# A change to a kernel

A Trainium2 kernel in raw Bass for eight cores. Each change is traced through the code before it is run; then its result is given, and at the end why.

## The inputs

From the reference program:

~~~python
D_MODEL = 1024
BATCH = 1
SEQ = 512
DEPTH = 1
MEM_LEN = 256
EPS = 1e-6
M_HEADS = 4
M_INNER = 2 * D_MODEL
M_HD = M_INNER // M_HEADS
M_CONV = 4
M_CHUNK = 128
A_HEADS = 8
A_QK = D_MODEL // 16
A_V = 2 * A_QK
A_WIDTH = A_HEADS * A_V
Q_BLOCK = 128
X_HEADS = 4
X_HD = D_MODEL // X_HEADS
X_WIDTH = X_HEADS * X_HD
REL_BUCKETS = 32
REL_MAX_DIST = 128
D_FF = 2816
N_BRANCH = 3
IN_SIZES = [M_INNER, M_INNER, M_HEADS, M_HEADS,
            A_HEADS * 2 * A_QK, A_HEADS * 2 * A_QK, A_WIDTH,
            X_WIDTH, N_BRANCH * D_MODEL]
IN_WIDTH = sum(IN_SIZES)
IN_SPLITS = [int(s) for s in np.cumsum(IN_SIZES)[:-1]]
kernel_name = 'hybrid_mlstm_diffattn_xattn_block'
~~~

The reference program's inputs, by name, type and shape, before any split over the cores:

~~~text
x: float32 [1, 512, 1024]
mem: float32 [1, 256, 1024]
positions: int32 [512]
rel_bias: float32 [32, 8]
ffn1_norm: float32 [1, 1024]
ffn1_w_gu: float32 [1, 1024, 5632]
ffn1_w_down: float32 [1, 2816, 1024]
mix_norm: float32 [1, 1024]
mem_norm: float32 [1, 1024]
w_in: float32 [1, 1024, 11272]
b_if: float32 [1, 8]
b_gate: float32 [1, 3072]
m_conv_w: float32 [1, 4, 2048]
m_conv_b: float32 [1, 2048]
m_wq: float32 [1, 4, 512, 512]
m_wk: float32 [1, 4, 512, 512]
m_wv: float32 [1, 4, 512, 512]
m_head_norm: float32 [1, 2048]
a_lam_q1: float32 [1, 64]
a_lam_k1: float32 [1, 64]
a_lam_q2: float32 [1, 64]
a_lam_k2: float32 [1, 64]
a_head_norm: float32 [1, 1024]
w_mem_kv: float32 [1, 1024, 2048]
w_branch_m: float32 [1, 2048, 1024]
w_branch_a: float32 [1, 1024, 1024]
w_branch_x: float32 [1, 1024, 1024]
w_out: float32 [1, 1024, 1024]
ffn2_norm: float32 [1, 1024]
ffn2_w_gu: float32 [1, 1024, 5632]
ffn2_w_down: float32 [1, 2816, 1024]
final_norm: float32 [1024]
~~~

## The kernel

This version passes the check below. Parts that the changes do not touch are left out, as marked.

~~~python
from contextlib import ExitStack
import numpy as np
import concourse.bass as bass
from concourse import mybir
F32 = mybir.dt.float32
F32R = mybir.dt.float32r
BF16 = mybir.dt.bfloat16
I32 = mybir.dt.int32
ALU = mybir.AluOpType
ACT = mybir.ActivationFunctionType
AX = mybir.AxisListType
CORES = 8
P = 128
S = 512
Q = S // CORES
OWN = slice(S - Q, S)
D = 1024
KD = D // P
NT = S // P
F = 2816
KF = F // P
COLS = 256
EPS = 1e-6
KB = 1024
MEM = 256
MT = MEM // P
M_HEADS = 4
M_INNER = 2 * D
M_HD = M_INNER // M_HEADS
MK = M_HD // P
XM = M_HEADS * MK
A_HEADS = 8
A_QK = 64
X_HEADS = 4
X_HD = D // X_HEADS
BUCKETS = 32
LAM_INIT = 0.2
M_SCALE = M_HD ** -0.5
A_SCALE = A_QK ** -0.5
X_SCALE = X_HD ** -0.5
HIDE = -1e30
KEYS4 = S // 4
QSTEP = 16
BSTEPS = Q // QSTEP
HALF = D // 2
C_XM, C_O, C_IF = 0, M_INNER, 2 * M_INNER
C_QA = C_IF + 2 * M_HEADS
C_KA, C_VA, C_QX, C_G = C_QA + D, C_QA + 2 * D, C_QA + 3 * D, C_QA + 4 * D
F_ROW = 32
GU = F // COLS
PARTS = ((0, 4), (4, 8), (8, GU))
LAST = len(PARTS) - 1
AHEAD = 2
HI_SLOTS = 3
def fill_blocks(h):
    if h + 1 < M_HEADS:
        return ("xm", 2 * (h + 1)), ("xm", 2 * (h + 1) + 1)
    return (("va", 0), ("va", 1)) if h + 1 == M_HEADS else (("va", 2), ("va", 3))
def next_fill(h):
    return fill_blocks(h + 1)[0] if h + 1 < M_HEADS else ("va", 2)
def fill_shape(name):
    return name, ("w_xm" if name[0] == "xm" else "w_va"), name[1], KD, COLS, True
def side_blocks(h):
    if h < 3:
        return [(("g", h, c), "w_g", 4 * h + c, 2, D, False) for c in range(4)]
    return [(("qa", c), "w_qa", c, 2, D, False) for c in range(4)]
def weight_blocks():
    order = []
    def split(name, tensor, index, kts=KD, cols=COLS):
        order.append((name, tensor, index, kts, cols, True))
    def plain(name, tensor, index, kts, cols):
        order.append((name, tensor, index, kts, cols, False))
    split(("gate1", 0), "gu1", 0)
# ... lines 74 to 98 left out
        order.extend(side_blocks(h))
        order.append(fill_shape(f1))
    plain(("wv", M_HEADS - 1), "wv", M_HEADS - 1, MK, M_HD)
    for name in fill_blocks(M_HEADS):
        order.append(fill_shape(name))
    for c in range(4):
        split(("ka", c), "w_ka", c)
        for b in range(2):
            plain(("bm", 2 * c + b), "w_bm", 2 * c + b, 2, D)
    for name in ("bx", "ba", "out"):
        for c in range(4):
            plain((name, c), f"w_{name}", c, 2, D)
    for i in range(GU + 2):
        if i < GU:
            for kh in range(2):
                plain(("gu2", i, kh), "gu2", 2 * i + kh, 4, 2 * COLS)
# ... lines 115 to 117 left out
BLOCKS = weight_blocks()
NUMBER = {b[0]: n for n, b in enumerate(BLOCKS)}
SPLIT = [n for n, b in enumerate(BLOCKS) if b[5]]
SPLIT_NO = {n: i for i, n in enumerate(SPLIT)}
HALVED = [b[0] for b in BLOCKS if b[0][0] in ("down1", "xm", "va", "ka")]
HALF_NO = {name: i for i, name in enumerate(HALVED)}
SLOTS = ([(144 + 8 * i, None) for i in range(4)] + [(136, ("up1", 3))]
         + [(120, ("xm", 2)), (128, ("xm", 2))]
         + [(16 + 8 * i, ("ka", 3)) for i in range(4)] + [(176 + 8 * i, ("ka", 3)) for i in range(3)]
         + [(48, ("bx", 3)), (56, ("bx", 3))])
def ring():
    held = [-1 if gate is None else NUMBER[gate] for _, gate in SLOTS]
    loads = [0] * len(SLOTS)
    out = []
    for n in range(len(BLOCKS)):
        slot = min((s for s in range(len(SLOTS)) if held[s] < n), key=lambda s: held[s])
        loads[slot] += 1
        out.append((slot, loads[slot], held[slot]))
        held[slot] = n
    return out
RING = ring()
TURNS = ["qx"]
# ... lines 140 to 142 left out
TURN = {n: i for i, n in enumerate(TURNS)}
ROWS = [n for n in TURNS if n[0] != "y"]
ROW = {n: i for i, n in enumerate(ROWS)}
PAR = {}
# ... lines 147 to 151 left out
PAR_COLS = _col
C_IDENT, C_FOLD, C_MASK = 0, P, 2 * P
CONST_COLS = 2 * P + Q
def build(nc, t):
    with ExitStack() as ctx:
        build_in(nc, t, ctx)
def build_in(nc, t, ctx):
    def sem(name):
        return ctx.enter_context(nc.semaphore(name))
    base = -(-nc.sbuf_base // 64) * 64
    def at(name, kb, shape, dtype=F32):
        return nc.alloc_sbuf_tensor_at(name, shape, dtype, offset=base + int(kb * KB))
    xT = at("xT", 0, [P, KD, S])
    h_hl = at("h_hl", 16, [P, 2, KD, S], F32R)
# ... lines 166 to 205 left out
    g_sig = at("g_sig", 0, [P, 3, HALF])
    ym = at("ym", 6, [P, XM, Q])
    q_x = at("q_x", 10, [P, KD, Q])
    yx = at("yx", 12, [P, KD, Q])
# ... lines 210 to 229 left out
    pv_f = at("pv_f", 103, [P, MK, Q])
    qa_bd = at("qa_bd", 104, [P, A_HEADS, P])
    o_f = at("o_f", 108, [P, COLS])
    y_t = at("y_t", 109, [P, COLS])
    junk = at("junk", 110, [P, COLS], BF16)
    va = at("va", 48, [P, NT, D])
    bias_sb = [at(f"bias_sb{i}", 64.0625 + 2 * i, [P, S]) for i in range(4)]
    probs = [at(f"probs{i}", 72.125 + 2 * i, [P, S]) for i in range(2)]
    a_T = [at(f"a_T{i}", 76.125 + i, [P, NT, Q]) for i in range(2)]
    a_mix = [at(f"a_mix{i}", 78.125 + 0.25 * i, [P, Q]) for i in range(2)]
    ka = [at(f"ka{i}", 80.125 + 2 * i, [P, S]) for i in range(4)]
    o_sq = at("o_sq", 88.125, [P, A_HEADS, Q])
    ya = at("ya", 90.125, [P, A_HEADS, Q])
    merged = at("merged", 96, [P, HALF])
    m_t = at("m_t", 98, [P, HALF])
    mg = at("mg", 100, [P, KD, Q])
    n_f = at("n_f", 102, [P, KD, Q])
    act2_T = at("act2_T", 104, [P, KF, Q])
    gs2 = [at(f"gs2_{i}", 109.5 + 0.5 * i, [P, P]) for i in range(2)]
    act2 = [at(f"act2_{i}", 110.5 + 0.5 * i, [P, P]) for i in range(2)]
    fin_gain = at("fin_gain", 92.125, [P, HALF])
    y_out = at("y_out", 88.125, [P, HALF])
    w_raw = [at(f"w_raw{i}", kb, [P, 2048]) for i, (kb, _) in enumerate(SLOTS)]
    w_lo = [at(f"w_lo{i}", kb, [P, 2048], F32R) for i, (kb, _) in enumerate(SLOTS)]
    w_hi = [at(f"w_hi{i}", 176 + 8 * i, [P, 2048], F32R) for i in range(HI_SLOTS)]
    ident = cst[:, C_IDENT:C_IDENT + P]
    fold = cst[:, C_FOLD:C_FOLD + P]
    stack = cst[:, C_FOLD:C_FOLD + Q]
    mask = cst[:, C_MASK:C_MASK + Q]
    bias_dram = nc.dram_tensor("bias_dram", [A_HEADS * 4, Q, KEYS4], F32, kind="Internal").ap()
    pair = [ctx.enter_context(nc.psum_tensor(f"pair{i}", [P, 2, S], F32)) for i in range(4)]
    def bank(b):
        return pair[b // 2][:, b % 2, :]
    def turned(b, tiles=MK):
        return bank(b)[:, 0:tiles * Q].rearrange("p (k q) -> p k q", q=Q)
    def pcol(name, k=0, n=1):
        return par[:, PAR[name][0] + k:PAR[name][0] + k + n]
    def half_rows(half):
        return slice(half * Q, (half + 1) * Q)
    def quarter(n):
        return slice(n * COLS, (n + 1) * COLS)
    raw_loaded = [sem(f"raw_loaded{i}") for i in range(len(SLOTS))]
    hi_made, lo_made, block_done, half_done = sem("hi_made"), sem("lo_made"), sem("block_done"), sem("half_done")
# ... lines 273 to 297 left out
    zeros_made, va_made, ka_made = sem("zeros_made"), sem("va_made"), sem("ka_made")
    a_scored, a_shifted, a_exp, a_mixed = sem("a_scored"), sem("a_shifted"), sem("a_exp"), sem("a_mixed")
    a_turned, a_T_made, a_out = sem("a_turned"), sem("a_T_made"), sem("a_out")
    a_sq_made, a_summed, a_r_made, ya_made = sem("a_sq_made"), sem("a_summed"), sem("a_r_made"), sem("ya_made")
    x_scored, x_max, x_exp, x_mixed = sem("x_scored"), sem("x_max"), sem("x_exp"), sem("x_mixed")
    x_turned, x_T_made, x_out, yx_made = sem("x_turned"), sem("x_T_made"), sem("x_out"), sem("yx_made")
# ... lines 304 to 311 left out
    def done(engine, name):
        engine.wait_ge(block_done, NUMBER[name] + 1)
    def tile_done(engine, name, j):
        if j == 0:
            engine.wait_ge(half_done, HALF_NO[name] + 1)
        else:
            done(engine, name)
    @block.sync
    def _(sp):
        for g in range(4):
            sp.dma_start(xT[:, 2 * g:2 * g + 2, :], t["xT"][:, 2 * g:2 * g + 2, :]).then_inc(x_loaded[g], 16)
        for n, (name, tensor, index, kts, cols, _) in enumerate(BLOCKS):
            slot, _, old = RING[n]
            if old >= 0:
                sp.wait_ge(block_done, old + 1)
            sp.dma_start(w_raw[slot][:, 0:kts * cols].rearrange("p (k c) -> p k c", c=cols), t[tensor][index])\
                .then_inc(raw_loaded[slot], 16)
        out_rows = t["out"].rearrange("q (j h c) -> h q j c", h=2, c=P)
        sp.wait_ge(out_made, 1)
# ... lines 331 to 335 left out
    def _(pool):
        pool.dma_start(pos_i[:, :], t["pos"]).then_inc(pos_loaded, 16)
        pool.dma_start(rb[:, :], t["rb"]).then_inc(pos_loaded, 16)
        pool.memset(ones[:, :], 1.0).then_inc(consts_made, 1)
        pool.memset(eps_c[:, :], EPS).then_inc(consts_made, 1)
        pool.memset(lamc[0:A_QK, :], 1.0).then_inc(consts_made, 1)
        pool.wait_ge(h_ready, KD)
        pool.dma_start(mem_f[:, :, :], t["memT"]).then_inc(mem_loaded, 16)
        for i in range(BSTEPS):
            pool.wait_ge(bias_made, i + 1)
            for j in range(4):
                pool.dma_start(bias_dram[:, i * QSTEP + 4 * j:i * QSTEP + 4 * j + 4, :],
                               bias_out[j * 32:(j + 1) * 32, :].rearrange("p (q c) -> p q c", q=4))\
                    .then_inc(bias_stored, 16)
        pool.wait_ge(bias_stored, 64 * BSTEPS)
        pool.wait_ge(xo_made, 1)
        pool.wait_ge(h_ready, 2 * KD)
        pool.wait_ge(h_own_made, 1)
        for half in range(2):
            pool.dma_start(g_sig[half_rows(half), :, :].rearrange("q b c -> q (b c)"),
                           t["b_gate"][half:half + 1, :].to_broadcast([Q, 3 * HALF])).then_inc(bg_loaded, 16)
        pool.memset(qa_bd[:, :, :], 0.0).then_inc(zeros_made, 1)
        pool.wait_ge(pv_ready, M_HEADS)
        for e in range(A_HEADS):
            if e >= 4:
                pool.wait_ge(a_shifted, e - 3)
            for half in range(2):
                pool.dma_start(bias_sb[e % 4][half_rows(half), :].rearrange("q (k c) -> q k c", k=4),
                               bias_dram[4 * e:4 * e + 4, :, :].rearrange("k q c -> q k c"))\
                    .then_inc(bias_loaded[e % 4], 16)
        pool.wait_ge(x_turned, 1)
        for half in range(2):
            pool.dma_start(fin_gain[half_rows(half), :], t["fin_gain"][half:half + 1, :].to_broadcast([Q, HALF]))\
                .then_inc(fin_loaded, 16)
        pool.wait_ge(fin_loaded, 32)
        pool.wait_ge(bg_loaded, 32)
    @block.scalar
    def _(act):
        a = nc.scalar
        chain = [0]
        def link(ins):
            chain[0] += 1
            ins.then_inc(chain_a, 1)
            act.wait_ge(chain_a, chain[0])
        def hi(n):
            kts, cols = BLOCKS[n][3:5]
            slot, loads, _ = RING[n]
            i = SPLIT_NO[n]
            act.wait_ge(raw_loaded[slot], 16 * loads)
            if i >= HI_SLOTS:
                act.wait_ge(block_done, SPLIT[i - HI_SLOTS] + 1)
            a.activation(w_hi[i % HI_SLOTS][:, 0:kts * cols], w_raw[slot][:, 0:kts * cols], ACT.Copy)\
                .then_inc(hi_made, 1)
        def ahead(name):
            hi(SPLIT[SPLIT_NO[NUMBER[name]] + AHEAD])
        def hi_of(name):
            hi(NUMBER[name])
        def ln_table():
            link(a.activation(smalls[:, 49:50], eps_c[:, 0:1], ACT.Ln))
        def rsqrt_mean(ready, count, out, ln, src, n, made):
            ln_table()
            act.wait_ge(ready, count)
            link(a.activation(ln, src, ACT.Ln, bias=eps_c[:, 0:1], scale=1.0 / n))
            a.activation(out, ln, ACT.Exp, scale=-0.5).then_inc(made, 1)
# ... lines 400 to 403 left out
        for g in range(4):
            act.wait_ge(x_loaded[g], 16)
            a.activation(sq[:, 2 * g:2 * g + 2, :], xT[:, 2 * g:2 * g + 2, :], ACT.Square).then_inc(sq_made, 1)
        hi(0)
        rsqrt_mean(sum_ready, 1, rinv[:, :], lnv[:, :], bank(4), D, r_made)
        for k in range(KD):
            act.wait_ge(h_f_made, k + 1)
            a.activation(h_hl[:, 0, k, :], act_f[:, k % 2, :], ACT.Copy).then_inc(h_hi_made, 1)
        hi(1)
        def bias_step(i):
            act.wait_ge(bias_summed, i + 1)
            if i:
                act.wait_ge(bias_stored, 64 * i)
            a.activation(bias_out[:, :], bank(7), ACT.Identity, bias=rb_base).then_inc(bias_made, 1)
        def mem_kv(c):
            done(act, ("mem", c))
            src = bank(c % 2).rearrange("p (j n) -> p j n", j=2)
            if c < 4:
                dst = k_x[:, 2 * c:2 * c + 2, :]
            else:
                dst = v_x[:, :, (c - 4) * COLS:(c - 3) * COLS]
            a.activation(dst, src, ACT.Copy).then_inc(mem_kv_made, 1)
        def gate_act(i):
            done(act, ("gate1", i))
            if i:
                act.wait_ge(act_made, i)
            a.activation(gate_s[:, :, :], pair[0][:, :, :], ACT.Silu).then_inc(gate_made, 1)
        ahead(("gate1", 0))
        gate_act(0)
        for p, (lo, hi_) in enumerate(PARTS):
            for i in range(lo, hi_):
# ... lines 435 to 442 left out
                if i == 1:
                    act.wait_ge(mem_loaded, 16)
                    a.activation(mem_sq[:, :, :], mem_f[:, :, :], ACT.Square).then_inc(mem_sq_made, 1)
                if i == 2:
                    rsqrt_mean(mem_summed, 1, rinv[:, 0:MEM], lnv[:, 0:MEM], bank(5)[:, 0:MEM], D, mem_r_made)
# ... lines 448 to 479 left out
        def rows(name, src):
            i = ROW[name]
            if i >= 2:
                act.wait_ge(tok_turned, TURN[ROWS[i - 2]] + 1)
            a.activation(tok[i % 2][:, 0:src.shape[1]], src, ACT.Copy).then_inc(tok_made, 1)
        def tap3(x):
            h, e = divmod(x, MK)
            act.wait_ge(xm_made, x + 1)
            a.activation(xc[h % 2][:, e, :], xm_f[h % 2][:, e, 3:3 + S], ACT.Identity, bias=pcol("m_conv_b", x),
                         scale=pcol("m_conv_w", 16 * 3 + x)).then_inc(tap_made, 1)
        def silu(x):
            h, e = divmod(x, MK)
            act.wait_ge(conv_made, x + 1)
            a.activation(xc[h % 2][:, e, :], xc[h % 2][:, e, :], ACT.Silu).then_inc(silu_made, 1)
        def va_copy(c, j):
            tile_done(act, ("va", c), j)
            a.activation(va[:, 2 * j:2 * j + 2, c * COLS:(c + 1) * COLS],
                         bank(j).rearrange("p (s n) -> p s n", s=2), ACT.Copy).then_inc(va_made, 1)
        def token_major(h, st):
            act.wait_ge(xt_turned, NT * h + st + 1)
            a.activation(xm_tok[:, st, :], bank(2), ACT.Copy).then_inc(xt_made, 1)
# ... lines 501 to 533 left out
        def head_sq(h):
            done(act, ("wv", h))
            act.wait_ge(den_made, h + 1)
            a.activation(junk[:, :], bank(3)[:, 0:COLS], ACT.Square, scale=smalls[:, 36:37],
                         accum_out=smalls[:, 40:41]).then_inc(y_sq_made, 1)
        def head_rms(h):
            act.wait_ge(y_folded, h + 1)
            link(a.activation(smalls[:, 41:42], bank(7)[:, 386:387], ACT.Ln, bias=eps_c[:, 0:1], scale=1.0 / M_HD))
            a.activation(smalls[:, 42:43], smalls[:, 41:42], ACT.Exp, scale=-0.5).then_inc(rms_made, 1)
        for h in range(M_HEADS):
# ... lines 544 to 546 left out
            def after_tile(f, j):
                if more:
                    tap3(x0 + 2 * f + j)
                else:
                    va_copy(f, j)
# ... lines 552 to 573 left out
            if h < 3:
                act.wait_ge(g_added, h + 1)
                a.activation(g_sig[:, h, :], g_sig[:, h, :], ACT.Sigmoid).then_inc(g_sig_made, 1)
            else:
                done(act, ("qa", 3))
# ... lines 579 to 585 left out
            if more:
                silu(x0 + 3)
        def ka_copy(e):
            tile_done(act, ("ka", e // 2), e % 2)
            if e >= 4:
                act.wait_ge(a_scored, e - 3)
            a.activation(ka[e % 4][:, :], bank(e % 2), ACT.Copy).then_inc(ka_made, 1)
        def exps(e):
            act.wait_ge(a_shifted, e + 1)
            a.activation(probs[e % 2][:, :], probs[e % 2][:, :], ACT.Exp, bias=smalls[:, 8 + e % 2:9 + e % 2],
                         scale=A_SCALE, accum_out=smalls[:, 10 + e % 2:11 + e % 2]).then_inc(a_exp, 1)
        def a_copy(e):
            act.wait_ge(a_turned, e + 1)
            a.activation(a_T[e % 2][:, :, :], turned(6 + e % 2), ACT.Copy).then_inc(a_T_made, 1)
        def a_square(n):
            act.wait_ge(a_out, 4 * n + 4)
            a.activation(o_sq[:, 4 * n:4 * n + 4, :].rearrange("p h q -> p (h q)"), bank(2 - n)[:, 0:COLS], ACT.Square)\
                .then_inc(a_sq_made, 1)
        def a_rms(n):
            flat = o_sq[:, 4 * n:4 * n + 4, :].rearrange("p h q -> p (h q)")
            act.wait_ge(a_summed, n + 1)
            link(a.activation(flat, bank(4 + 2 * n)[:, 0:COLS], ACT.Ln, bias=eps_c[:, 0:1], scale=1.0 / P))
            a.activation(flat, flat, ACT.Exp, scale=-0.5).then_inc(a_r_made, 1)
# ... lines 609 to 613 left out
        hi_of(("ka", 0))
        va_copy(3, 0)
        va_copy(3, 1)
        hi_of(("ka", 1))
        ka_copy(0)
        ka_copy(1)
        exps(0)
        exps(1)
        hi_of(("ka", 2))
        ka_copy(2)
        ka_copy(3)
        a_copy(0)
        a_copy(1)
        hi_of(("ka", 3))
        exps(2)
        exps(3)
        ka_copy(4)
        a_copy(2)
        a_copy(3)
        ka_copy(5)
# ... lines 634 to 647 left out
        def mg_copy(n):
            act.wait_ge(mg_turned, n + 1)
            a.activation(mg[:, 4 * n:4 * n + 4, :], turned(6 + n), ACT.Copy).then_inc(mg_made, 1)
        def rms(first, out, made):
            for n in range(2):
                act.wait_ge(x2_made, first + n + 1)
                a.activation(m_t[:, quarter(n)], xo[:, quarter(n)], ACT.Square,
                             accum_out=smalls[:, 43 + n:44 + n]).then_inc(x2_sq_made, 1)
            ln_table()
            act.wait_ge(x2_folded, first // 2 + 1)
            link(a.activation(smalls[:, 45:46], bank(7)[:, 386:387], ACT.Ln, bias=eps_c[:, 0:1], scale=1.0 / D))
            a.activation(out, smalls[:, 45:46], ACT.Exp, scale=-0.5).then_inc(made, 1)
# ... lines 660 to 663 left out
        def act2_copy(i):
            act.wait_ge(act2_turned, i + 1)
            a.activation(act2_T[:, 2 * i:2 * i + 2, :], turned(2 + i % 2, 2), ACT.Copy).then_inc(act2_ready, 1)
        for i in range(GU + 1):
            if i < GU:
# ... lines 669 to 677 left out
    def _(dve):
        v = nc.vector
        chain = [0]
        def link(ins):
            chain[0] += 1
            ins.then_inc(chain_d, 1)
            dve.wait_ge(chain_d, chain[0])
        def lo(n):
            kts, cols = BLOCKS[n][3:5]
            slot, i = RING[n][0], SPLIT_NO[n]
            dve.wait_ge(hi_made, i + 1)
            w = slice(0, kts * cols)
            v.tensor_tensor(w_lo[slot][:, w], w_raw[slot][:, w], w_hi[i % HI_SLOTS][:, w].bitcast(F32), ALU.subtract)\
                .then_inc(lo_made, 1)
        def ahead(name):
            lo(SPLIT[SPLIT_NO[NUMBER[name]] + AHEAD])
        def lo_of(name):
            lo(NUMBER[name])
        def cols_bc(cols, tiles):
            return cols.unsqueeze(2).to_broadcast([P, tiles, Q])
        def positions():
# ... lines 699 to 732 left out
        def bias_step(i):
            if i >= 2:
                dve.wait_ge(bias_summed, i - 1)
            v.tensor_tensor(past[i % 2][:, :, :],
                            pq_s[:, i * QSTEP:(i + 1) * QSTEP].unsqueeze(2).to_broadcast([P, QSTEP, KEYS4]),
                            pk_s[:, :].unsqueeze(1).to_broadcast([P, QSTEP, KEYS4]), ALU.is_ge).then_inc(past_made, 1)
        def norm_all(gain, ready, k0, k1, base):
            def h_f(k):
                if k - k0 >= 2:
                    dve.wait_ge(ready, base + k - 1)
                elif k == k0 and base + k0:
                    dve.wait_ge(*((ready, base + k0) if k0 else (act_ready, GU)))
                v.scalar_tensor_tensor(out=act_f[:, k % 2, :], in0=xT[:, k, :], scalar=pcol(gain, k), in1=rinv[:, :],
                                       op0=ALU.mult, op1=ALU.mult).then_inc(h_f_made, 1)
# ... lines 747 to 809 left out
        def xm_copy(x):
            h, e = divmod(x, MK)
            tile_done(dve, ("xm", x // 2), x % 2)
            v.tensor_tensor(xm_f[h % 2][:, e, 3:3 + S], bank(x % 2), valid[:, :], ALU.mult).then_inc(xm_made, 1)
        def taps(x):
            h, e = divmod(x, MK)
            dve.wait_ge(tap_made, x + 1)
            for tap in range(3):
                ins = v.scalar_tensor_tensor(out=xc[h % 2][:, e, :], in0=xm_f[h % 2][:, e, tap:tap + S],
                                             scalar=pcol("m_conv_w", 16 * tap + x), in1=xc[h % 2][:, e, :],
                                             op0=ALU.mult, op1=ALU.add)
                if tap < 2:
                    link(ins)
            ins.then_inc(conv_made, 1)
        def turned_copy(name, dst, b=7, tiles=MK):
            dve.wait_ge(tok_turned, TURN[name] + 1)
            v.tensor_copy(dst, turned(b, tiles)).then_inc(fm_made, 1)
# ... lines 827 to 830 left out
        link(v.scalar_tensor_tensor(out=g_a[:, :], in0=g_f[:, :], scalar=0.0, in1=g_a[:, :], op0=ALU.min,
                                    op1=ALU.subtract))
# ... lines 833 to 880 left out
        def pv_copy(h):
            dve.wait_ge(pv_ready, h + 1)
            v.tensor_copy(pv_f[:, :, :], bank(6)[:, COLS:].rearrange("p (s q) -> p s q", q=Q)).then_inc(pv_made, 1)
            den, d = bank(7)[:, 384:385], smalls[:, 38:39]
            link(v.scalar_tensor_tensor(out=d, in0=den, scalar=-1.0, in1=em_c[:, h:h + 1], op0=ALU.mult, op1=ALU.max))
            link(v.tensor_tensor(d, den, d, ALU.max))
            v.reciprocal(smalls[:, 36:37], d).then_inc(den_made, 1)
        def y_tok(h):
            dve.wait_ge(o_made, h + 1)
            dve.wait_ge(rms_made, h + 1)
            rr = smalls[:, 37:38]
            link(v.tensor_tensor(rr, smalls[:, 36:37], smalls[:, 42:43], ALU.mult))
            v.scalar_tensor_tensor(out=y_t[:, :], in0=bank(3)[:, 0:COLS], scalar=rr, in1=o_f[:, :], op0=ALU.mult,
                                   op1=ALU.mult).then_inc(y_tok_made, 1)
        def y_m(h):
            dve.wait_ge(tok_turned, TURN[f"y{h}"] + 1)
            v.tensor_tensor(ym[:, MK * h:MK * (h + 1), :], turned(7), cols_bc(pcol("m_head_norm", MK * h, MK), MK),
                            ALU.mult).then_inc(fm_made, 1)
        for h in range(M_HEADS):
# ... lines 900 to 917 left out
            if h < 3:
                if h == 0:
                    dve.wait_ge(bg_loaded, 32)
                done(dve, ("g", h, 3))
                v.tensor_tensor(g_sig[:, h, :], bank(4), g_sig[:, h, :], ALU.add).then_inc(g_added, 1)
            lo_of(next_fill(h))
            if more:
# ... lines 925 to 934 left out
        def shift(e):
            dve.wait_ge(a_scored, e + 1)
            dve.wait_ge(bias_loaded[e % 4], 32 * (e // 4 + 1))
            if e >= 2:
                dve.wait_ge(a_turned, e - 1)
            top = smalls[:, 12 + e % 2:13 + e % 2]
            link(v.tensor_tensor_reduce(probs[e % 2][:, :], bank(4 + e % 2), bias_sb[e % 4][:, :], 1.0, HIDE * 10,
                                        ALU.add, ALU.max, top))
            v.tensor_scalar(smalls[:, 8 + e % 2:9 + e % 2], top, -A_SCALE, None, ALU.mult).then_inc(a_shifted, 1)
        def mix(e):
            dve.wait_ge(a_exp, e + 1)
            r = smalls[:, 14 + e % 2:15 + e % 2]
            link(v.reciprocal(r, smalls[:, 10 + e % 2:11 + e % 2]))
            link(v.tensor_tensor(r, r, lamc[:, :], ALU.mult))
            v.tensor_scalar(a_mix[e % 2][:, :], stack, r, None, ALU.mult).then_inc(a_mixed, 1)
        def a_norm(n):
            r = slice(4 * n, 4 * n + 4)
            dve.wait_ge(a_r_made, n + 1)
            link(v.tensor_tensor(ya[:, r, :], turned(2 - n), o_sq[:, r, :], ALU.mult))
            v.tensor_tensor(ya[:, r, :], ya[:, r, :], cols_bc(par[:, PAR_COLS + 4 * n:PAR_COLS + 4 * n + 4], 4),
                            ALU.mult).then_inc(ya_made, 1)
        pv_copy(M_HEADS - 1)
        lo_of(("va", 3))
        y_tok(M_HEADS - 1)
        lo_of(("ka", 0))
# ... lines 960 to 984 left out
            mix(e)
        dve.wait_ge(g_sig_made, 3)
        done(dve, ("bm", 7))
        v.tensor_tensor(merged[:, :], bank(3), g_sig[:, 0, :], ALU.mult).then_inc(bm_used, 1)
        a_norm(0)
        done(dve, ("bx", 3))
        link(v.tensor_tensor(m_t[:, :], bank(0), g_sig[:, 2, :], ALU.mult))
        dve.wait_ge(bm_used, 1)
        v.tensor_tensor(merged[:, :], merged[:, :], m_t[:, :], ALU.add).then_inc(bx_used, 1)
        a_norm(1)
        done(dve, ("ba", 3))
        dve.wait_ge(bx_used, 1)
        for n in range(2):
            c = quarter(n)
            link(v.tensor_tensor(m_t[:, c], bank(5)[:, c], g_sig[:, 1, c], ALU.mult))
            v.tensor_tensor(merged[:, c], merged[:, c], m_t[:, c], ALU.add).then_inc(merged_made, 1)
        done(dve, ("out", 3))
        for n in range(2):
# ... lines 1003 to 1027 left out
    def _(pe):
        mm = nc.tensor.matmul
        def take(name):
            n = NUMBER[name]
            kts, cols = BLOCKS[n][3:5]
            slot, i = RING[n][0], SPLIT_NO[n]
            pe.wait_ge(lo_made, i + 1)
            return (w_hi[i % HI_SLOTS][:, 0:kts * cols].rearrange("p (k c) -> p k c", c=cols),
                    w_lo[slot][:, 0:kts * cols].rearrange("p (k c) -> p k c", c=cols))
        def product(out, wh, wl, xh, xl, first, last):
            mm(out, wh, xh, start=first, stop=False)
            mm(out, wh, xl, start=False, stop=False)
            return mm(out, wl, xh, start=False, stop=last)
        def own(name, out, x, k0=0, first=True, last=True):
            n = NUMBER[name]
            kts, cols = BLOCKS[n][3:5]
            slot, loads, _ = RING[n]
            pe.wait_ge(raw_loaded[slot], 16 * loads)
            w = w_raw[slot][:, 0:kts * cols].rearrange("p (k h c) -> p k h c", k=kts, h=2)
            for k in range(kts):
                for half in range(2):
                    ins = mm(out[half_rows(half), :], x(k0 + k), w[:, k, half, :], start=first and k == 0,
                             stop=last and k == kts - 1, tile_position=(0, half * Q))
            ins.then_inc(block_done, 1)
        def h_tile(k):
            return h_own[:, k, :]
        def turn(name):
            n = TURN[name]
            if name[0] == "y":
                pe.wait_ge(y_tok_made, int(name[1]) + 1)
                src = y_t
            else:
                pe.wait_ge(tok_made, ROW[name] + 1)
                src = tok[ROW[name] % 2]
            if n:
                pe.wait_ge(fm_made, n)
            for j in range(4 if name in ("qx", "qa") else 2):
                ins = nc.tensor.transpose(bank(7)[:, j * P:(j + 1) * P], src[:, j * P:(j + 1) * P], ident)
            ins.then_inc(tok_turned, 1)
        def all_tokens(name, outs, x_hl, ready=None):
            wh, wl = take(name)
            kts = BLOCKS[NUMBER[name]][3]
            for k in range(kts):
                if ready:
                    pe.wait_ge(ready[0], ready[1] + k + 1)
                for j, out in enumerate(outs):
                    c = slice(j * P, (j + 1) * P)
                    ins = product(out, wh[:, k, c], wl[:, k, c], x_hl[:, 0, k, :], x_hl[:, 1, k, :], k == 0,
                                  k == kts - 1)
            ins.then_inc(block_done, 1)
        def tile_of(name, j, out, x_hl):
            wh, wl = take(name)
            kts = BLOCKS[NUMBER[name]][3]
            c = slice(j * P, (j + 1) * P)
            for k in range(kts):
                ins = product(out, wh[:, k, c], wl[:, k, c], x_hl[:, 0, k, :], x_hl[:, 1, k, :], k == 0, k == kts - 1)
            ins.then_inc(block_done if j else half_done, 1)
        def mem_block(c):
            if c < 2:
# ... lines 1087 to 1111 left out
        def bias_step(i):
            pe.wait_ge(past_made, i + 1)
            if i:
                pe.wait_ge(bias_made, i)
            for j in range(4):
                for part in range(3):
                    ins = mm(bank(7)[j * 32:(j + 1) * 32, :], step_b[part][:, :],
                             past[i % 2][:, 4 * j:4 * j + 4, :].rearrange("p q c -> p (q c)"), start=part == 0,
                             stop=part == 2, tile_position=(0, 32 * j))
            ins.then_inc(bias_summed, 1)
        def gate_block(i):
            if i:
                pe.wait_ge(gate_made, i)
            all_tokens(("gate1", i), [pair[0][:, j, :] for j in range(2)], h_hl, (h_ready, 0) if i == 0 else None)
        def mix_sum(m):
            if m == 0:
                pe.wait_ge(act_made, GU)
            pe.wait_ge(mix_sq_made, m + 1)
            mm(bank(2), ones[:, :], sqb[m % 2][:, :], start=m == 0, stop=m == KD - 1).then_inc(mix_summed, 1)
# ... lines 1131 to 1170 left out
        def xm_tile(x):
            if x < 2:
                pe.wait_ge(mem_kv_made, 8)
            else:
                pe.wait_ge(xm_made, x - 1)
            tile_of(("xm", x // 2), x % 2, bank(x % 2), h_hl)
        def va_tile(c, j):
            if c:
                pe.wait_ge(va_made, 2 * (c - 1) + j + 1)
            else:
                pe.wait_ge(xm_made, XM - 1 + j)
            wh, wl = take(("va", c))
            for st in (2 * j, 2 * j + 1):
                out = bank(j)[:, st % 2 * COLS:(st % 2 + 1) * COLS]
                r = slice(st * P, (st + 1) * P)
                for k in range(KD):
                    ins = product(out, h_hl[:, 0, k, r], h_hl[:, 1, k, r], wh[:, k, :], wl[:, k, :], k == 0, k == KD - 1)
            ins.then_inc(block_done if j else half_done, 1)
# ... lines 1189 to 1237 left out
        def token_major(h, st):
            n = NT * h + st
            if n:
                pe.wait_ge(xt_made, n)
            for e in range(MK):
                ins = nc.tensor.transpose(bank(2)[:, e * P:(e + 1) * P],
                                          xm_f[h % 2][:, e, 3 + st * P:3 + (st + 1) * P], ident)
            ins.then_inc(xt_turned, 1)
        def head_num(h):
            if h == 0:
                pe.wait_ge(yx_made, 1)
            pe.wait_ge(pv_made, h + 1)
            own(("wv", h), bank(3)[:, 0:COLS], lambda k: pv_f[:, k, :])
        def head_fold(h):
            pe.wait_ge(y_sq_made, h + 1)
            mm(bank(7)[:, 386:387], fold, smalls[:, 40:41], start=True, stop=True).then_inc(y_folded, 1)
        for h in range(M_HEADS):
            def fill_tile(f, j):
                if h + 1 < M_HEADS:
                    xm_tile(MK * (h + 1) + 2 * f + j)
                else:
                    va_tile(f, j)
# ... lines 1260 to 1295 left out
            pe.wait_ge(sw_made, h + 1)
            pe.wait_ge(xt_made, NT * (h + 1))
            for e in range(MK):
                for st in range(NT):
# ... lines 1300 to 1302 left out
                for st in range(NT):
                    ins = mm(bank(7)[half_rows(half), 384:385], s_w[:, st, :], ones[:, 0:1], start=st == 0,
                             stop=st == NT - 1, tile_position=(0, half * Q))
            ins.then_inc(pv_ready, 1)
        def ka_tile(e):
            c, j = divmod(e, 2)
            if c:
                pe.wait_ge(ka_made, e - 1)
            else:
                pe.wait_ge(va_made, 7 + j)
            tile_of(("ka", c), j, bank(j), h_hl)
        def scores(e):
            pe.wait_ge(ka_made, e + 1)
            if e >= 2:
                pe.wait_ge(a_shifted, e - 1)
            mm(bank(4 + e % 2), qa_bd[:, e, :], ka[e % 4][:, :], start=True, stop=True).then_inc(a_scored, 1)
        def mixed(e):
            pe.wait_ge(a_mixed, e + 1)
            if e >= 2:
                pe.wait_ge(a_T_made, e - 1)
            for k in range(NT):
                ins = mm(bank(6 + e % 2)[:, k * Q:(k + 1) * Q], probs[e % 2][:, k * P:(k + 1) * P], a_mix[e % 2][:, :],
                         start=True, stop=True)
            ins.then_inc(a_turned, 1)
        def head_out(e):
            pe.wait_ge(a_T_made, e + 1)
            for k in range(NT):
                ins = mm(bank(2 - e // 4)[:, e % 4 * Q:(e % 4 + 1) * Q], va[:, k, e * P:(e + 1) * P], a_T[e % 2][:, k, :], start=k == 0,
                         stop=k == NT - 1)
            ins.then_inc(a_out, 1)
        def head_sum(n):
            pe.wait_ge(a_sq_made, n + 1)
            mm(bank(4 + 2 * n)[:, 0:COLS], ones[:, :], o_sq[:, 4 * n:4 * n + 4, :].rearrange("p h q -> p (h q)"),
               start=True, stop=True).then_inc(a_summed, 1)
        def bm_block(m):
            own(("bm", m), bank(3), lambda k: ym[:, k, :], 2 * m, m == 0, m == 7)
        def bx_block(c):
            own(("bx", c), bank(0), lambda k: yx[:, k, :], 2 * c, c == 0, c == 3)
        va_tile(2, 0)
        head_num(M_HEADS - 1)
        va_tile(2, 1)
        head_fold(M_HEADS - 1)
        va_tile(3, 0)
        turn(f"y{M_HEADS - 1}")
        va_tile(3, 1)
        turn("qa")
        ka_tile(0)
        ka_tile(1)
        bm_block(0)
        bm_block(1)
        pe.wait_ge(fm_made, TURN["qa"] + 1)
        scores(0)
        scores(1)
        ka_tile(2)
        ka_tile(3)
        mixed(0)
        mixed(1)
        scores(2)
        scores(3)
        bm_block(2)
        bm_block(3)
        head_out(0)
        head_out(1)
        ka_tile(4)
        mixed(2)
        mixed(3)
        ka_tile(5)
        scores(4)
        scores(5)
        bm_block(4)
        bm_block(5)
        head_out(2)
        head_out(3)
        ka_tile(6)
        mixed(4)
        mixed(5)
        ka_tile(7)
        scores(6)
        scores(7)
        bm_block(6)
        bm_block(7)
        pe.wait_ge(ka_made, 8)
        head_out(4)
        head_out(5)
        bx_block(0)
        bx_block(1)
        mixed(6)
        mixed(7)
        pe.wait_ge(a_shifted, A_HEADS)
        head_sum(0)
        bx_block(2)
        head_out(6)
        head_out(7)
        bx_block(3)
        head_sum(1)
        for c in range(4):
            if c % 2 == 0:
                pe.wait_ge(ya_made, c // 2 + 1)
            own(("ba", c), bank(5), lambda k: ya[:, k, :], 2 * c, c == 0, c == 3)
        def turn_rows(b, src, n):
            for j in range(2):
                c = n * COLS + j * P
                ins = nc.tensor.transpose(bank(b)[:, j * P:(j + 1) * P], src[:, c:c + P], ident)
            return ins
        for n in range(2):
            pe.wait_ge(merged_made, n + 1)
            turn_rows(6 + n, merged, n).then_inc(mg_turned, 1)
        for c in range(4):
            if c % 2 == 0:
# ... lines 1412 to 1416 left out
        def fold_x(first):
            pe.wait_ge(x2_sq_made, first + 2)
            for n in range(2):
                ins = mm(bank(7)[:, 386:387], fold, smalls[:, 43 + n:44 + n], start=n == 0, stop=n == 1)
            ins.then_inc(x2_folded, 1)
        def turn_act(i):
            pe.wait_ge(act2_made, i + 1)
            if i >= 2:
                pe.wait_ge(act2_ready, i - 1)
            nc.tensor.transpose(bank(2 + i % 2)[:, 0:P], act2[i % 2][:, :], ident).then_inc(act2_turned, 1)
# ... lines 1427 to 1441 left out
        fold_x(2)
def column_blocks(w, cols):
    rows, n = w.shape
    return np.ascontiguousarray(w.reshape(rows // P, P, n // cols, cols).transpose(2, 1, 0, 3))
def halved(w):
    rows, n = w.shape
    return w.reshape(rows, n // (2 * P), 2, P).transpose(0, 2, 1, 3).reshape(rows, n)
def own_blocks(w, kts):
    rows, n = w.shape
    return np.ascontiguousarray(w.reshape(-1, kts, P, n).transpose(0, 2, 1, 3))
def head_blocks(w):
    return np.concatenate([own_blocks(halved(x), MK) for x in w])
def feature_major(a):
    return np.ascontiguousarray(a.T.reshape(-1, P, a.shape[0]).transpose(1, 0, 2))
def bucket_starts():
    n = np.arange(1, 256)
    large = 16 + (np.log(np.maximum(n, 1) / np.float32(16)) / np.log(128 / 16) * 16).astype(np.int32)
    bucket = np.where(n < 16, n, np.minimum(large, BUCKETS - 1))
    first = [0.5] + [float(n[np.argmax(bucket >= b)]) for b in range(1, BUCKETS)]
    return np.tile(np.array(first, np.float32), 4).reshape(P, 1)
def constants():
    slot, q = np.arange(P)[:, None], np.arange(Q)[None, :]
    eye, own = np.eye(P, dtype=np.float32), np.eye(Q, dtype=np.float32)
    hidden = np.where(slot <= P - Q + q, 0.0, HIDE).astype(np.float32)
    return np.concatenate([eye, np.tile(own, (2, 2)), hidden], axis=1)
def layer_arrays(a):
# ... lines 1468 to 1499 left out
    before = np.concatenate([rb[0:1], rb[:-1]])
    first = np.tile(np.repeat(rb[0], 4), 4).reshape(P, 1)
    out["rb"] = np.concatenate([np.tile(rb, (4, 1)), np.tile(before, (4, 1)), first, bucket_starts()], axis=1)
    return {n: np.ascontiguousarray(x) for n, x in out.items()}
def core_arrays(a, core):
    def rotated(x):
        return np.roll(x, -Q * (core + 1), axis=0)
    valid = (np.arange(S) >= S - Q * (core + 1)).astype(np.float32)
    return {"xT": feature_major(rotated(a["x"])), "pos": rotated(a["positions"]).reshape(1, S),
            "valid": np.ascontiguousarray(np.tile(valid, (P, 1)))}
def kernel(**inputs):
# ... lines 1511 to 1520 left out
    t = {name: nc.dram_tensor(f"in_{name}", x.shape, _mybir.dt.from_np(x.dtype), kind="ExternalInput").ap()
         for name, x in maps[0].items()}
    t["out"] = nc.dram_tensor("out", (Q, D), F32, kind="ExternalOutput").ap()
# ... lines 1524 to 1528 left out
~~~

## The check

Each version is built for the chip and then run in the instruction-level simulator with its race detector on. The run must end, and the outputs must be finite and agree with the reference within bounds. A version can fail by a data race, a semaphore race, a deadlock, NaN or inf, wrong values, a read of memory that it has not written, or a refusal by the build. The simulator fills memory that was never written with NaN and refuses most reads of bytes that still belong to an earlier tile. The race detector takes semaphore waits and drains, with what follows from them, as order. Queue order serves between TensorE's matmuls and transposes, except in the row-tile case below; on another engine it does not order a compute instruction's write after an earlier compute instruction's read, whatever the distance. It also counts as data races, when nothing orders them, two engines on one PSUM bank and 32-partition quadrant, reads included; two matmuls from different row tiles of one tiling mode into one bank and quadrant; and two Pool instructions in which different Q7 cores both read or both write the same 16 partitions, the cores being counted from each operand's start partition. A wait on an engine's compute instruction covers its earlier compute instructions. Most reads of SBUF or PSUM bytes last written under another tensor's name are refused, padding included.

## Change 1, to the kernel above

~~~diff
--- before.py
+++ after.py
@@ -51,7 +51,7 @@
 PARTS = ((0, 4), (4, 8), (8, GU))
 LAST = len(PARTS) - 1
 AHEAD = 2
-HI_SLOTS = 3
+HI_SLOTS, HI_LATER = 3, 2
 def fill_blocks(h):
     if h + 1 < M_HEADS:
         return ("xm", 2 * (h + 1)), ("xm", 2 * (h + 1) + 1)
@@ -102,10 +102,13 @@
     for name in fill_blocks(M_HEADS):
         order.append(fill_shape(name))
     for c in range(4):
+        plain(("bm", 2 * c), "w_bm", 2 * c, 2, D)
         split(("ka", c), "w_ka", c)
-        for b in range(2):
-            plain(("bm", 2 * c + b), "w_bm", 2 * c + b, 2, D)
-    for name in ("bx", "ba", "out"):
+        plain(("bm", 2 * c + 1), "w_bm", 2 * c + 1, 2, D)
+        if c:
+            plain(("bx", c - 1), "w_bx", c - 1, 2, D)
+    plain(("bx", 3), "w_bx", 3, 2, D)
+    for name in ("ba", "out"):
         for c in range(4):
             plain((name, c), f"w_{name}", c, 2, D)
     for i in range(GU + 2):
@@ -121,10 +124,20 @@
 SPLIT_NO = {n: i for i, n in enumerate(SPLIT)}
 HALVED = [b[0] for b in BLOCKS if b[0][0] in ("down1", "xm", "va", "ka")]
 HALF_NO = {name: i for i, name in enumerate(HALVED)}
-SLOTS = ([(144 + 8 * i, None) for i in range(4)] + [(136, ("up1", 3))]
-         + [(120, ("xm", 2)), (128, ("xm", 2))]
-         + [(16 + 8 * i, ("ka", 3)) for i in range(4)] + [(176 + 8 * i, ("ka", 3)) for i in range(3)]
-         + [(48, ("bx", 3)), (56, ("bx", 3))])
+def hi_slots():
+    held = [-1] * HI_SLOTS
+    out = []
+    for i, n in enumerate(SPLIT):
+        later = i - SPLIT_NO[NUMBER[("if", 0)]] - 1
+        slot = i % HI_SLOTS if later < 0 else later % HI_LATER
+        out.append((slot, held[slot]))
+        held[slot] = n
+    return out
+HI = hi_slots()
+SLOTS = ([(144 + 8 * i, None) for i in range(4)] + [(136, ("up1", 3)), (192, ("if", 0))]
+         + [(120, ("xm", 2)), (128, ("xm", 2)), (88, ("ka", 0)), (96, ("ka", 0))]
+         + [(16 + 8 * i, ("ka", 3)) for i in range(4)] + [(176 + 8 * i, ("ka", 3)) for i in range(2)]
+         + [(80, ("bx", 2)), (64, ("bx", 3)), (48, ("ba", 0)), (56, ("ba", 0)), (72, ("ba", 0))])
 def ring():
     held = [-1 if gate is None else NUMBER[gate] for _, gate in SLOTS]
     loads = [0] * len(SLOTS)
@@ -233,22 +246,22 @@
     y_t = at("y_t", 109, [P, COLS])
     junk = at("junk", 110, [P, COLS], BF16)
     va = at("va", 48, [P, NT, D])
-    bias_sb = [at(f"bias_sb{i}", 64.0625 + 2 * i, [P, S]) for i in range(4)]
-    probs = [at(f"probs{i}", 72.125 + 2 * i, [P, S]) for i in range(2)]
-    a_T = [at(f"a_T{i}", 76.125 + i, [P, NT, Q]) for i in range(2)]
-    a_mix = [at(f"a_mix{i}", 78.125 + 0.25 * i, [P, Q]) for i in range(2)]
-    ka = [at(f"ka{i}", 80.125 + 2 * i, [P, S]) for i in range(4)]
-    o_sq = at("o_sq", 88.125, [P, A_HEADS, Q])
-    ya = at("ya", 90.125, [P, A_HEADS, Q])
-    merged = at("merged", 96, [P, HALF])
-    m_t = at("m_t", 98, [P, HALF])
-    mg = at("mg", 100, [P, KD, Q])
-    n_f = at("n_f", 102, [P, KD, Q])
+    bias_sb = [at(f"bias_sb{i}", 64 + 2 * i, [P, S]) for i in range(4)]
+    probs = [at(f"probs{i}", 72 + 2 * i, [P, S]) for i in range(2)]
+    a_T = [at(f"a_T{i}", 76 + i, [P, NT, Q]) for i in range(2)]
+    a_mix = [at(f"a_mix{i}", 78 + 0.25 * i, [P, Q]) for i in range(2)]
+    ka = [at(f"ka{i}", 80 + 2 * i, [P, S]) for i in range(4)]
+    o_sq = at("o_sq", 108, [P, A_HEADS, Q])
+    ya = at("ya", 110, [P, A_HEADS, Q])
+    merged = at("merged", 6, [P, HALF])
+    m_t = at("m_t", 8, [P, HALF])
+    mg = at("mg", 10, [P, KD, Q])
+    n_f = at("n_f", 12, [P, KD, Q])
     act2_T = at("act2_T", 104, [P, KF, Q])
     gs2 = [at(f"gs2_{i}", 109.5 + 0.5 * i, [P, P]) for i in range(2)]
     act2 = [at(f"act2_{i}", 110.5 + 0.5 * i, [P, P]) for i in range(2)]
-    fin_gain = at("fin_gain", 92.125, [P, HALF])
-    y_out = at("y_out", 88.125, [P, HALF])
+    fin_gain = at("fin_gain", 14, [P, HALF])
+    y_out = at("y_out", 0, [P, HALF])
     w_raw = [at(f"w_raw{i}", kb, [P, 2048]) for i, (kb, _) in enumerate(SLOTS)]
     w_lo = [at(f"w_lo{i}", kb, [P, 2048], F32R) for i, (kb, _) in enumerate(SLOTS)]
     w_hi = [at(f"w_hi{i}", 176 + 8 * i, [P, 2048], F32R) for i in range(HI_SLOTS)]
@@ -363,7 +376,7 @@
                 pool.dma_start(bias_sb[e % 4][half_rows(half), :].rearrange("q (k c) -> q k c", k=4),
                                bias_dram[4 * e:4 * e + 4, :, :].rearrange("k q c -> q k c"))\
                     .then_inc(bias_loaded[e % 4], 16)
-        pool.wait_ge(x_turned, 1)
+        pool.wait_ge(x_out, 1)
         for half in range(2):
             pool.dma_start(fin_gain[half_rows(half), :], t["fin_gain"][half:half + 1, :].to_broadcast([Q, HALF]))\
                 .then_inc(fin_loaded, 16)
@@ -382,9 +395,10 @@
             slot, loads, _ = RING[n]
             i = SPLIT_NO[n]
             act.wait_ge(raw_loaded[slot], 16 * loads)
-            if i >= HI_SLOTS:
-                act.wait_ge(block_done, SPLIT[i - HI_SLOTS] + 1)
-            a.activation(w_hi[i % HI_SLOTS][:, 0:kts * cols], w_raw[slot][:, 0:kts * cols], ACT.Copy)\
+            hi_slot, before = HI[i]
+            if before >= 0:
+                act.wait_ge(block_done, before + 1)
+            a.activation(w_hi[hi_slot][:, 0:kts * cols], w_raw[slot][:, 0:kts * cols], ACT.Copy)\
                 .then_inc(hi_made, 1)
         def ahead(name):
             hi(SPLIT[SPLIT_NO[NUMBER[name]] + AHEAD])
@@ -589,7 +603,7 @@
             tile_done(act, ("ka", e // 2), e % 2)
             if e >= 4:
                 act.wait_ge(a_scored, e - 3)
-            a.activation(ka[e % 4][:, :], bank(e % 2), ACT.Copy).then_inc(ka_made, 1)
+            a.activation(ka[e % 4][:, :], bank(0), ACT.Copy).then_inc(ka_made, 1)
         def exps(e):
             act.wait_ge(a_shifted, e + 1)
             a.activation(probs[e % 2][:, :], probs[e % 2][:, :], ACT.Exp, bias=smalls[:, 8 + e % 2:9 + e % 2],
@@ -599,7 +613,7 @@
             a.activation(a_T[e % 2][:, :, :], turned(6 + e % 2), ACT.Copy).then_inc(a_T_made, 1)
         def a_square(n):
             act.wait_ge(a_out, 4 * n + 4)
-            a.activation(o_sq[:, 4 * n:4 * n + 4, :].rearrange("p h q -> p (h q)"), bank(2 - n)[:, 0:COLS], ACT.Square)\
+            a.activation(o_sq[:, 4 * n:4 * n + 4, :].rearrange("p h q -> p (h q)"), bank(2 - 2 * n)[:, 0:COLS], ACT.Square)\
                 .then_inc(a_sq_made, 1)
         def a_rms(n):
             flat = o_sq[:, 4 * n:4 * n + 4, :].rearrange("p h q -> p (h q)")
@@ -617,13 +631,13 @@
         hi_of(("ka", 1))
         ka_copy(0)
         ka_copy(1)
+        hi_of(("ka", 2))
         exps(0)
         exps(1)
-        hi_of(("ka", 2))
         ka_copy(2)
-        ka_copy(3)
         a_copy(0)
         a_copy(1)
+        ka_copy(3)
         hi_of(("ka", 3))
         exps(2)
         exps(3)
@@ -687,7 +701,7 @@
             slot, i = RING[n][0], SPLIT_NO[n]
             dve.wait_ge(hi_made, i + 1)
             w = slice(0, kts * cols)
-            v.tensor_tensor(w_lo[slot][:, w], w_raw[slot][:, w], w_hi[i % HI_SLOTS][:, w].bitcast(F32), ALU.subtract)\
+            v.tensor_tensor(w_lo[slot][:, w], w_raw[slot][:, w], w_hi[HI[i][0]][:, w].bitcast(F32), ALU.subtract)\
                 .then_inc(lo_made, 1)
         def ahead(name):
             lo(SPLIT[SPLIT_NO[NUMBER[name]] + AHEAD])
@@ -950,7 +964,7 @@
         def a_norm(n):
             r = slice(4 * n, 4 * n + 4)
             dve.wait_ge(a_r_made, n + 1)
-            link(v.tensor_tensor(ya[:, r, :], turned(2 - n), o_sq[:, r, :], ALU.mult))
+            link(v.tensor_tensor(ya[:, r, :], turned(2 - 2 * n), o_sq[:, r, :], ALU.mult))
             v.tensor_tensor(ya[:, r, :], ya[:, r, :], cols_bc(par[:, PAR_COLS + 4 * n:PAR_COLS + 4 * n + 4], 4),
                             ALU.mult).then_inc(ya_made, 1)
         pv_copy(M_HEADS - 1)
@@ -988,7 +1002,7 @@
         v.tensor_tensor(merged[:, :], bank(3), g_sig[:, 0, :], ALU.mult).then_inc(bm_used, 1)
         a_norm(0)
         done(dve, ("bx", 3))
-        link(v.tensor_tensor(m_t[:, :], bank(0), g_sig[:, 2, :], ALU.mult))
+        link(v.tensor_tensor(m_t[:, :], bank(1), g_sig[:, 2, :], ALU.mult))
         dve.wait_ge(bm_used, 1)
         v.tensor_tensor(merged[:, :], merged[:, :], m_t[:, :], ALU.add).then_inc(bx_used, 1)
         a_norm(1)
@@ -1032,7 +1046,7 @@
             kts, cols = BLOCKS[n][3:5]
             slot, i = RING[n][0], SPLIT_NO[n]
             pe.wait_ge(lo_made, i + 1)
-            return (w_hi[i % HI_SLOTS][:, 0:kts * cols].rearrange("p (k c) -> p k c", c=cols),
+            return (w_hi[HI[i][0]][:, 0:kts * cols].rearrange("p (k c) -> p k c", c=cols),
                     w_lo[slot][:, 0:kts * cols].rearrange("p (k c) -> p k c", c=cols))
         def product(out, wh, wl, xh, xl, first, last):
             mm(out, wh, xh, start=first, stop=False)
@@ -1306,11 +1320,11 @@
             ins.then_inc(pv_ready, 1)
         def ka_tile(e):
             c, j = divmod(e, 2)
-            if c:
-                pe.wait_ge(ka_made, e - 1)
+            if e:
+                pe.wait_ge(ka_made, e)
             else:
-                pe.wait_ge(va_made, 7 + j)
-            tile_of(("ka", c), j, bank(j), h_hl)
+                pe.wait_ge(va_made, 7)
+            tile_of(("ka", c), j, bank(0), h_hl)
         def scores(e):
             pe.wait_ge(ka_made, e + 1)
             if e >= 2:
@@ -1327,7 +1341,7 @@
         def head_out(e):
             pe.wait_ge(a_T_made, e + 1)
             for k in range(NT):
-                ins = mm(bank(2 - e // 4)[:, e % 4 * Q:(e % 4 + 1) * Q], va[:, k, e * P:(e + 1) * P], a_T[e % 2][:, k, :], start=k == 0,
+                ins = mm(bank(2 - e // 4 * 2)[:, e % 4 * Q:(e % 4 + 1) * Q], va[:, k, e * P:(e + 1) * P], a_T[e % 2][:, k, :], start=k == 0,
                          stop=k == NT - 1)
             ins.then_inc(a_out, 1)
         def head_sum(n):
@@ -1337,7 +1351,7 @@
         def bm_block(m):
             own(("bm", m), bank(3), lambda k: ym[:, k, :], 2 * m, m == 0, m == 7)
         def bx_block(c):
-            own(("bx", c), bank(0), lambda k: yx[:, k, :], 2 * c, c == 0, c == 3)
+            own(("bx", c), bank(1), lambda k: yx[:, k, :], 2 * c, c == 0, c == 3)
         va_tile(2, 0)
         head_num(M_HEADS - 1)
         va_tile(2, 1)
@@ -1347,53 +1361,54 @@
         va_tile(3, 1)
         turn("qa")
         ka_tile(0)
+        bm_block(0)
         ka_tile(1)
-        bm_block(0)
         bm_block(1)
         pe.wait_ge(fm_made, TURN["qa"] + 1)
         scores(0)
         scores(1)
         ka_tile(2)
-        ka_tile(3)
         mixed(0)
         mixed(1)
+        bm_block(2)
+        ka_tile(3)
+        bm_block(3)
         scores(2)
         scores(3)
-        bm_block(2)
-        bm_block(3)
+        pe.wait_ge(va_made, 8)
+        bx_block(0)
         head_out(0)
         head_out(1)
         ka_tile(4)
         mixed(2)
         mixed(3)
+        bm_block(4)
         ka_tile(5)
+        bm_block(5)
         scores(4)
         scores(5)
-        bm_block(4)
-        bm_block(5)
+        bx_block(1)
         head_out(2)
         head_out(3)
         ka_tile(6)
         mixed(4)
         mixed(5)
+        bm_block(6)
         ka_tile(7)
+        bm_block(7)
         scores(6)
         scores(7)
-        bm_block(6)
-        bm_block(7)
+        bx_block(2)
         pe.wait_ge(ka_made, 8)
         head_out(4)
         head_out(5)
-        bx_block(0)
-        bx_block(1)
+        bx_block(3)
         mixed(6)
         mixed(7)
         pe.wait_ge(a_shifted, A_HEADS)
         head_sum(0)
-        bx_block(2)
         head_out(6)
         head_out(7)
-        bx_block(3)
         head_sum(1)
         for c in range(4):
             if c % 2 == 0:
~~~

### Trace

1. The diff, hunk by hunk.
- `HI_SLOTS, HI_LATER = 3, 2`: count of w_hi buffers, three early and two later.
- `weight_blocks`: bm, ka and bx are interleaved; ba and out follow.
- `hi_slots()`/`HI` and `SLOTS`: w_hi slot per split block. Raw slots, new or with a new gate: 192 gated if0; 88 and 96 gated ka0; 80 gated bx2; 64 gated bx3; 48, 56 and 72 gated ba0.
- Buffers move: bias_sb 64, probs 72, a_T 76, a_mix 78, ka 80, o_sq 108, ya 110, merged 6, m_t 8, mg 10, n_f 12, fin_gain 14, y_out 0.
- Pool: fin_gain waits `x_out` in place of `x_turned`.
- ACT `hi`, DVE `lo`, PE `take`: index by `HI`.
- ACT: ka_copy reads bank 0; a_square reads bank 2-2n; hi(ka2) and ka_copy(3) are reordered.
- DVE: a_norm reads bank 2-2n; m_t reads bank 1.
- PE: ka tiles all use bank 0 with new waits; head_out uses banks 2 and 0; bx uses bank 1; the schedule is reordered.

2. Does `block_done` still count in BLOCKS order? The list gives bm0, ka0, bm1 | bm2, ka1, bm3, bx0 | bm4, ka2, bm5, bx1 | bm6, ka3, bm7, bx2 | bx3 | ba. On PE, ka_tile(0) increments `half_done`, then come bm_block(0), ka_tile(1) (ka0 done) and bm_block(1). Middle trip: ka_tile(4), bm4, ka_tile(5) (ka2 done), bm5, bx1. Last trip: ka_tile(6), bm6, ka_tile(7), bm7, bx2, bx3. The two orders match, so every `NUMBER + 1` wait names the right block.

3. Bank 0. ka_tile(0) waits `va_made` 7, the copy of va(3,0) out of bank 0. ka_tile(e) waits `ka_made` e, the copy of the tile before. head_out(4) writes bank 0 after `pe.wait_ge(ka_made, 8)`. a_square(1) waits `a_out` 8, and a_norm(1) waits `a_r_made` 2, which follows it. Nothing overlaps there.

4. Bank 1. Last earlier use: va_copy(3, 1), which makes `va_made` 8. bx_block(0) comes after `pe.wait_ge(va_made, 8)`. DVE reads bank 1 after `done(dve, ("bx", 3))`. The four bx blocks accumulate with `start` only at c == 0, and no printed matmul between them writes bank 1. The two halves are column tiles on separate partitions. The out blocks' bank is on left-out lines, but they come behind `merged_made`, after DVE's reads of banks 0 and 1.

5. Can ACT's new order stall in the ka phase? hi(ka2) waits for ka0, its slot's holder two split blocks back. ka0 needs only ka_tile(1), which waits `ka_made` 1 from ka_copy(0), issued before. hi(ka3) waits for ka1, that is ka_tile(3), needing `ka_made` 3 from ka_copy(2), also issued before. a_copy(0) and a_copy(1) need mixed(0) and mixed(1), which PE issues before ka_tile(3); they need exps(0) and exps(1), issued before. No cycle in the printed part.

6. The switch of w_hi slots at if0. The first later block takes slot 0, and its wait is for whichever block held it, possibly if0 itself. If hi(xm0) is issued before ACT work that if0 depends on, that would stall. The lines of `weight_blocks` that fix the index of if0, and the ACT lines around it, are left out, so this remains open and carries no verdict. The 192 slot is refilled only after `block_done` of if0, and no later HI entry uses index 2.

7. Low addresses. merged (6-8) and m_t (8-10) cover ym (6-10): DVE writes merged after bm7 is done and m_t after bx3 is done, both after PE's reads of ym. mg at 10 and n_f at 12 cover q_x and yx; mg comes behind merged, and n_f's writer is on left-out lines. y_out covers g_sig[:, 0], last read for merged. fin_gain takes 14-16, once xT's tail; Pool has waited `h_ready` 2*KD and `h_own_made`. What else lay there in the cross-attention is left out.

8. High addresses. o_sq 108-110 covers o_f and y_t. a_square(0) waits `a_out` 4, after turn(y3), which waits `y_tok_made` 4. ya (110-112) covers junk, last written by head_sq(3). `y_folded` and later waits put that before a_norm. Slot 96 covers pv_f at 103, read by wv3 before ka0. Other residents of 88-104 are left out.

9. New gates against the last readers. Slot 80-88 covers ka[0..3], last read by scores(7). PE order is scores(6), scores(7), bx_block(2), so gate bx2 is late enough. Slots 48 and 56 cover va, last read by head_out(7), ahead of ba0. Slot 72-80 covers probs, a_T and a_mix, last read by mixed(7) and head_out(7), also ahead of ba0; shift(7) wrote probs before mixed(7).

10. Slot 64-72 covers bias_sb[0..3], and its gate is `(64, ("bx", 3))`. The last readers are on DVE, not PE: `v.tensor_tensor_reduce(probs[e % 2][:, :], bank(4 + e % 2), bias_sb[e % 4][:, :]...` for e = 6 (68-70) and e = 7 (70-72). Is shift(7) finished when bx3 is done? PE's waits up to bx_block(3): scores(7) waits `ka_made` 8 and `a_shifted` 6; head_out(4) and head_out(5) wait `a_T_made` 5 and 6; bx blocks wait only `raw_loaded`. `pe.wait_ge(a_shifted, A_HEADS)` stands after bx_block(3), as do mixed(6) and mixed(7). None of these waits asks for `a_shifted` 7 or 8.

11. Could another wait carry it? `ka_made` 8 cannot: shift(7) needs scores(7), which itself needs `ka_made` 8. `a_mixed` 6 cannot: mixed(5) precedes scores(6) on PE, so mix(5) comes before shift(6). `a_T_made` 6 comes from a_copy(5). It would cover shift(7) only if ACT put exps(7) ahead of a_copy(5). Those ACT lines are left out, but the printed rhythm puts a_copy(0) and a_copy(1) ahead of exps(2), and a_copy(2) and a_copy(3) beside ka_copy(4) and ka_copy(5).

12. Is the slot really filled on that gate? `ring()` takes the slot with the smallest `held`. After bx2's holders come those with bx3, so one of the ba, out or gu2 blocks goes into 64. SP's only wait for it is `sp.wait_ge(block_done, old + 1)` with old = bx3, and its earlier waits are for smaller counts. A [P, 2048] fp32 block is 8 KiB and covers 64-72 in full. So the DMA write is unordered with shift(6) and shift(7), and with the Pool DMA that fills bias_sb[3] for e = 7. In the version before, the bx3 gate stood behind `a_shifted` 8 and head_out(7), and it guarded va; bx_block(3) has since moved ahead of that wait while its gate now guards bias_sb.

13. Weighing. The printed waits leave the load into 64-72 unordered with DVE's last two bias_sb reads. A detector that goes by semaphore order should report this on any schedule, whatever the timing. The one escape is the left-out ACT order of step 11. A stall at the if0 switch (step 6) would come earlier but rests on unseen lines. The forecast is a data race on bias_sb.

Verdict before the run: it fails with a data race (chance of passing: 13 in 100).

### Result

The version failed with a data race.

~~~text
RaceCondition: Single-core race (core 0)
WRITE(w_raw17_170) without proper synchronization with prior op READ(bias_sb2_128) which is DVE instruction #385, but this WRITE is only synchronized with DVE instructions through #384. The current op is SDMA packets on HWDGE queue of SP (qSPDynamicHW) engines 0,1,2,3,4,5,6,7,8,9,10,11,12,13,14,15 (#132 on engine 0).
Prior Instruction I-2029 : DVE TENSOR_TENSOR_REDUCE_ADD_MAX wait:S[a_turned]>=5 out=[dt.float32@probs0_130_set:[[512, 128], [1, 512]], dt.float32@smalls_66_set+12:[[64, 128], [1, 1]]] in=[dt.float32@pair2_set:[[1024, 128], [1, 512]], dt.float32@bias_sb2_128_set:[[512, 128], [1, 512]], -10000000000000000000000000000000, 1] isa_opcode=174 verify=True op_name=TENSOR_TENSOR_REDUCE_ADD_MAX rd1_en=True subdim=0 shape=CustomDveShape.TTSS imm2=0.0 row=1 perf_max=0 stateful=False 
Current Instruction I-458 :  SP DMACopy wait:S[block_done]>=111 out=[dt.float32@w_raw17_170_set:[[2048, 128], [1, 2048]]] in=[dt.float32@in_down2_set+262144:[[2048, 128], [1, 2048]]] queue=qSPDynamicHW mode=Copy oob_is_err=True cce_op=AluOpType.bypass single_packet=False ant_dge_precooked=True  update:S[raw_loaded17]+=16
~~~

## Trying a fix

Steps 10 and 12 found this. `w_raw17` is the 64 slot; `block_done>=111` is bx3's gate, on a `down2` load; DVE #385, waiting `a_turned` 5, is shift(6) reading `bias_sb2`. The gate must follow `a_shifted` 8; ba0 does, without moving PE work.

~~~diff
--- before.py
+++ after.py
@@ -138,5 +138,5 @@
          + [(120, ("xm", 2)), (128, ("xm", 2)), (88, ("ka", 0)), (96, ("ka", 0))]
          + [(16 + 8 * i, ("ka", 3)) for i in range(4)] + [(176 + 8 * i, ("ka", 3)) for i in range(2)]
-         + [(80, ("bx", 2)), (64, ("bx", 3)), (48, ("ba", 0)), (56, ("ba", 0)), (72, ("ba", 0))])
+         + [(80, ("bx", 2)), (64, ("ba", 0)), (48, ("ba", 0)), (56, ("ba", 0)), (72, ("ba", 0))])
 def ring():
     held = [-1 if gate is None else NUMBER[gate] for _, gate in SLOTS]
~~~

PE issues ba0 after `pe.wait_ge(a_shifted, A_HEADS)`, so its `block_done` covers shift(6), shift(7) and, through `bias_loaded`, the Pool fills. `ring()` may give some late blocks other slots, but each still waits for an earlier block, so no cycle follows. The space is unchanged. The other printed gates hold in the recount. What remains is a fault that this one hid, among the left-out final stages or the users of the moved buffers. Chance of passing: 77 in 100.

The patched version passed the check.

The run confirms that gating the 64 slot on ba0 orders its refill after the `bias_sb` reads; the patched version was not run on a chip. The patch cures the fault and keeps the rest of change 1. It gives up the earlier refill of that slot, which now waits for `ya_made` 1 and ba0 too. Moving the `a_shifted` wait ahead of `bx_block(3)` would be another place. No run tested each hunk alone.

## Why change 1 failed

The rule is the checker's: only waits and drains, with what follows from them, order a refill after another engine's read. Before the change no late load slot covered `bias_sb`: the two gated on bx3, at 48 and 56, covered `va` up to 64 KB. A chip could be harmed: the Trainium skill's overview calls unsynchronised concurrent access to the same memory a real hazard, and weights landing early would replace bias values.

The trace in hindsight. The forecast of a data race on `bias_sb` was right. Steps 10 and 12 decided it. Two details of step 12 are false. The first is "one of the ba, out or gu2 blocks goes into 64"; the message shows a block from `in_down2`. The second is "its earlier waits are for smaller counts": `bx3` itself sits in a slot of lower index, so `ring()` refills that slot first, and that load waits for the same count. The overlap and the gate are unaffected, since an equal count adds no order. Step 11 rested on left-out ACT lines for `a_copy(5)`; the message settles it, since the order stopped just short of `shift(6)`. The stall doubt in step 6 is settled by the patched version, which keeps the same `HI` slots and passed. The left-out residents of steps 7 and 8 are settled the same way, as far as the simulator shows.

To carry over. When blocks are reordered and buffers moved under load slots, check for each slot that the load's waits cover, directly or through other waits, the last access on every engine and queue, not just PE's own last use. Here the load waits only for its gate block, so that block has to lie, on PE, behind waits that give this cover.
